# A change to a kernel

A Trainium2 kernel in raw Bass. Each change is traced through the code before it is run; then its result is given, and at the end why.

## The inputs

From the reference program:

~~~python
D_MODEL = 1024
BATCH = 1
SEQ = 512
DEPTH = 1
A_HEADS = 8
A_HEAD_DIM = 64
A_WIDTH = A_HEADS * A_HEAD_DIM
IDX_HEADS = 8
IDX_DIM = 32
TOPK_MAX = 256
DSA_BLOCK = 64
S5_WIDTH = 512
S5_GROUP = 16
S5_GROUPS = S5_WIDTH // S5_GROUP
S5_STATE = 64
DT_MIN = 0.001
DT_MAX = 0.1
GLA_HEADS = 4
GLA_DK = 64
GLA_DV = 128
GLA_QK = GLA_HEADS * GLA_DK
GLA_VW = GLA_HEADS * GLA_DV
GLA_RANK = 16
GLA_TAU = 16.0
GLA_CHUNK = 64
N_BRANCH = 3
BRANCH_WIDTH = 512
D_FF = 2816
CONV_W = 3
EPS = 1e-6
IN_SPLITS = (A_WIDTH, A_WIDTH, A_WIDTH,
             IDX_HEADS * IDX_DIM, IDX_DIM, IDX_HEADS,
             S5_WIDTH,
             GLA_QK, GLA_QK, GLA_VW, GLA_VW,
             GLA_RANK,
             N_BRANCH * D_MODEL)
D_IN = sum(IN_SPLITS)
kernel_name = 'hybrid_gated_dsa_s5_gla_trunk'
~~~

The reference program's inputs, by name, type and shape:

~~~text
x: float32 [1, 512, 1024]
c: float32 [1, 1024]
mix_mod_w: float32 [1, 1024, 3072]
mix_mod_b: float32 [1, 3072]
mix_pre_g: float32 [1, 1024]
mix_post_g: float32 [1, 1024]
w_in: float32 [1, 1024, 6968]
s5_lam_re: float32 [1, 32, 64]
s5_lam_im: float32 [1, 32, 64]
s5_log_dt: float32 [1, 32]
s5_b_re: float32 [1, 32, 64, 16]
s5_b_im: float32 [1, 32, 64, 16]
s5_c_re: float32 [1, 32, 16, 64]
s5_c_im: float32 [1, 32, 16, 64]
s5_d: float32 [1, 512]
s5_w_glu: float32 [1, 512, 1024]
gla_w_gate: float32 [1, 16, 256]
gla_b_gate: float32 [1, 256]
gla_norm_g: float32 [1, 4, 128]
w_branch: float32 [1, 3, 512, 1024]
w_out: float32 [1, 1024, 1024]
ffn_mod_w: float32 [1, 1024, 3072]
ffn_mod_b: float32 [1, 3072]
ffn_pre_g: float32 [1, 1024]
ffn_post_g: float32 [1, 1024]
ffn_w_up: float32 [1, 1024, 5632]
ffn_conv_w: float32 [1, 3, 5632]
ffn_conv_b: float32 [1, 5632]
ffn_w_down: float32 [1, 2816, 1024]
~~~

## The kernel

This version passes the check below. Parts that the changes do not touch are left out, as marked.

~~~python
from contextlib import ExitStack
import math
import concourse.bass as bass
from concourse import mybir
F32 = mybir.dt.float32
F32R = mybir.dt.float32r
U32 = mybir.dt.uint32
ALU = mybir.AluOpType
ACT = mybir.ActivationFunctionType
AX = mybir.AxisListType
P = 128
T = 512
D = 1024
NT = T // P
NK = D // P
HA, DH = 8, 64
HI, DI = 8, 32
TOPK = min(256, T // 4)
BW = 512
NB = BW // P
NBR = 3
SG, SP_, SN = 32, 16, 64
GP = SG // 2
L = P // SP_
NM = T // L
GH, GDK, GDV, GC = 4, 64, 128, 64
NC = T // GC
RANK = 16
TAU = 16.0
FF = 2816
NF = FF // P
EPS = 1e-6
# ... lines 33 to 37 left out
V_MB, V_PRE, V_POST, V_C, V_SD, V_GB, V_GN, V_FMB, V_FPRE, V_FPOST = 0, 24, 32, 40, 48, 52, 54, 58, 82, 90
V_CW, V_CB, V_LR, V_LI, V_N = 98, 230, 274, 290, 306
RING = 3
SW = 256
def count_up(parts):
    at, n = {}, 0
    for name, uses in parts:
        at[name] = n
        n += uses
    return at
SLAB = count_up([("mod", 8), ("iq", 1), ("u", 2), ("q", 2), ("k", 2), ("v", 2), ("gq", 1), ("gk", 1),
# ... lines 49 to 64 stand in the diff
        self.eng, self.sem, self.n = eng, sem, 0
    def do(self, ins):
        ins.then_inc(self.sem, 1)
        self.n += 1
    def settle(self):
        self.eng.wait_ge(self.sem, self.n)
def trunk_kernel(nc, x, c, mix_mod_w, mix_mod_b, mix_pre_g, mix_post_g, w_in, s5_lam_re, s5_lam_im, s5_log_dt,
# ... lines 72 to 75 left out
    with ctx:
        def sb(name, shape, dt=F32):
            return ctx.enter_context(nc.sbuf_tensor(name, shape, dt))
        def sem(name):
            return ctx.enter_context(nc.semaphore(name))
        def sems(name, n):
            return [sem(f"{name}{i}") for i in range(n)]
        with ExitStack() as early:
# ... lines 84 to 86 left out
            ys = region(early, "ys", [P, NBR, NB, T])
            hT = region(early, "hT", [P, NK, T])
# ... lines 89 to 94 left out
            a_v = region(early, "a_v", [P, 2048])[:, :]
            mb = region(early, "mb", [P, NT, T])
            a_idx = region(early, "a_idx", [P, 2048])[:, :]
        w_lo = sb("w_lo", [P, RING, NK * SW], F32R)
        ys_lo = sb("ys_lo", [P, NBR, NB, T], F32R)
        h_lo = sb("h_lo", [P, NK, T], F32R)
        m_lo = sb("m_lo", [P, NK, T], F32R)
        m_hi = sb("m_hi", [P, NK, T], F32R)
        fmod_slab = sb("fmod_slab", [P, NK, SW])
        ys_hi0 = sb("ys_hi0", [P, NB, T], F32R)
# ... lines 105 to 108 left out
        ys_hi1 = sb("ys_hi1", [P, NB, T], F32R)
        ys_hi2 = sb("ys_hi2", [P, NB, T], F32R)
        h_hi = sb("h_hi", [P, NK, T], F32R)
        ys_hi = (ys_hi0, ys_hi1, ys_hi2)
# ... lines 113 to 115 left out
        vT = sb("vT", [P, V_N])
        ident = sb("ident", [P, P])
        wide = sb("wide", [P, (L - 1) * SP_ + P])
        mean = sb("mean", [P, P])
        chunkmask = sb("chunkmask", [P, P])
        csil = sb("csil", [P, NK])
        mod = sb("mod", [P, 24])
        fmod = sb("fmod", [P, 24])
# ... lines 124 to 128 left out
        stat = sb("stat", [P, 64])
        amax = sb("amax", [P, NT, HA])
# ... lines 131 to 137 left out
        gemv = sb("gemv", [P, 2, SW])
        bank = [ctx.enter_context(nc.psum_tensor(f"bank{i}", [P, 512], F32)) for i in range(8)]
        x_keep = nc.dram_tensor("x_keep", (P, NK, T), F32).ap()
# ... lines 141 to 170 left out
        gq, gk, cum, e1 = (tiles(a_w1[:, 1024 * i:1024 * i + 1024], 2) for i in range(4))
        e2, e3 = (tiles(a_w1t[:, 1024 * i:1024 * i + 1024], 2) for i in range(2))
        ktok = a_w1t[:, 2048:3072].rearrange("p (a d) -> p a d", a=NT)
        tail = tiles(a_w1t[:, 3072:4096], 2)
        gv, sr, og = tiles(a_ub, NT), tiles(a_w2, GH), tiles(a_u, NT)
        sprev = ys[:, 2].rearrange("p a t -> p (a t)").rearrange("p (a c e) -> p a c e", a=2, c=NC)
        gatt = a_tmp.rearrange("p (h t q) -> p h t q", h=GH, t=NT)
        keep, osq = a_s5[:, 0:512], a_s5[:, 512:1024]
        logit, prob = tiles(a_idx[:, 0:1024], 2), tiles(a_wk[:, 0:1024], 2)
# ... lines 180 to 185 stand in the diff
        cb, gl = tiles(a_k, 4), tiles(a_v[:, 0:1024], 2)
        xo = arena[:, 0:NT * D].rearrange("p (t d) -> p t d", t=NT)
        slab_in = sems("slab_in", RING)
        slab_used = sem("slab_used")
# ... lines 190 to 196 stand in the diff
        fmod_in, modg_in = sem("fmod_in"), sem("modg_in")
        fmod_used = sem("fmod_used")
        mod_k, gemv_k = sem("mod_k"), sem("gemv_k")
        acc_done = sem("acc_done")
        acc_out = sems("acc_out", 4)
        side_done = sem("side_done")
        side_out = sems("side_out", 3)
        slow_done = sem("slow_done")
        slow_out = sem("slow_out")
        vstep, astep, gstep = sem("vstep"), sem("astep"), sem("gstep")
        x_in, vec_in, c_in, b_in, dt_in, small_in = (sem(n) for n in (
            "x_in", "vec_in", "c_in", "b_in", "dt_in", "small_in"))
        x_kept, x_back, u_store, ub_in, y_store, y_in, out_st = (sem(n) for n in (
# ... lines 210 to 225 left out
        p_ready = sem("p_ready")
        r_sig = sem("r_sig")
        f_abs, f_exp, f_cum, f_tail = sem("f_abs"), sem("f_exp"), sem("f_cum"), sem("f_tail")
        g_zero, g_dec, g_k = sem("g_zero"), sem("g_dec"), sem("g_k")
        carried = sem("carried")
        o_sum, o_root, o_inv, o_norm = sem("o_sum"), sem("o_root"), sem("o_inv"), sem("o_norm")
# ... lines 232 to 236 left out
        def acc(n):
            return bank[n % 4]
        def side(n):
            return bank[4 + n % 3]
        slow = bank[7]
        def acc_read(eng, n):
            eng.wait_ge(acc_done, n + 1)
        def acc_copied(eng, n):
            eng.wait_ge(acc_out[n % 4], n // 4 + 1)
        def side_read(eng, n):
            eng.wait_ge(side_done, n + 1)
        def side_copied(eng, n):
            eng.wait_ge(side_out[n % 3], n // 3 + 1)
        def slow_read(eng, n):
            eng.wait_ge(slow_done, n + 1)
# ... lines 252 to 259 left out
        def rows(w):
            return w.rearrange("(k p) n -> p k n", p=P)
# ... lines 262 to 264 left out
        def o_part(b):
            return og[:, 2 * (b // 2):2 * (b // 2) + 2, :].rearrange("p t (h d e) -> p t d h e", h=2, d=2)[:, :, b % 2]
        @block.sync
        def _(sp):
            def load(s, view, src):
                if s >= RING:
                    sp.wait_ge(slab_used, s - RING + 1)
                sp.dma_start(view, src).then_inc(slab_in[s % RING], 16)
# ... lines 273 to 279 left out
            slabs("mod", mix_mod_w[0], 0, 8)
            slabs("iq", win, C_IQ, 1)
            slabs("u", win, C_U, 2)
            slabs("q", win, C_AQ, 2)
            slabs("k", win, C_AK, 2)
            half_slabs("v", win, C_AV)
            slabs("gq", win, C_GQ, 1)
            slabs("gk", win, C_GK, 1)
            half_slabs("gv", win, C_GV)
# ... lines 289 to 296 stand in the diff
                    jj, i = step // NBR, step % NBR
                    for m, (w, kt, col) in enumerate(((win, NK, C_GL + D * i), (w_branch[0, i], NB, 0))):
                        s = SLAB["merge"] + 2 * step + m
                        sp.wait_ge(slab_used, it * 12 + (s - RING + 1 - 12))
                        sp.dma_start(slab_k(s)[:, 0:kt, :], rows(w[:, bass.ds(it * (2 * SW) + (col + SW * (jj - 2)), SW)])
                                     ).then_inc(slab_in[s % RING], 16)
                    sp.wait_ge(fmod_used, it * 6 + (step - 5))
                    sp.dma_start(fmod_slab[:, :, :], rows(ffn_mod_w[0][:, bass.ds(it * (6 * SW) + SW * (step - 6), SW)])
                                 ).then_inc(fmod_in, 16)
            slabs("out", w_out[0], 0, 4)
            up = ffn_w_up[0]
            with sp.Fori(0, 3) as it:
                for m in range(6):
                    s, half, pair = SLAB["up"] + m, m % 2, m // 2
                    at = sp.snap(it * (3 * SW) + (FF * half + SW * pair))
                    free = sp.snap(it * 6 + (s - RING + 1))
                    sp.wait_ge(slab_used, free)
                    sp.dma_start(slab_k(s), rows(up[:, bass.ds(at, SW)])).then_inc(slab_in[s % RING], 16)
            for m in range(18, 22):
                s, col = SLAB["up"] + m, FF * (m % 2) + SW * (m // 2)
# ... lines 317 to 320 left out
            for n in range(8):
                acc_copied(sp, ACC["xo"] + n)
                tok, col = slice(P * (n % NT), P * (n % NT) + P), slice(BW * (n // NT), BW * (n // NT) + BW)
# ... lines 324 to 326 left out
        def _(pool):
# ... lines 328 to 385 left out
            for b in range(4):
                side_copied(pool, SIDE["y"] + b)
            for j in range(L):
                pool.dma_start(y_dram[:, :, j, :].rearrange("g p m -> p g m"),
                               yblk[SP_ * j:SP_ * j + SP_, :, :]).then_inc(y_store, 16)
            pool.wait_ge(y_store, 16 * L)
            pool.dma_start(yback, y_dram.rearrange("(a g) p j m -> (g p) a (j m)", a=NB)).then_inc(y_in, 16)
            pool.memset(a_tmp, 0.0).then_inc(g_zero, 1)
            pool.memset(sprev[:, :, 0, :], 0.0).then_inc(g_zero, 1)
# ... lines 395 to 419 stand in the diff
            for s in range(3):
                pool.tensor_copy(dst[s], cols[:, :, :, 2 * s:2 * s + 2]).then_inc(taps, 1)
            with pool.Fori(1, 3) as it:
                for s in range(3):
                    n = ACC["up"] + 4 * s - 9
                    pool.wait_ge(acc_out[n % 4], it * 3 + (n // 4 + 1))
                    pool.tensor_copy(dst[s], cols[:, :, :, bass.ds(it * 6 + 2 * s, 2)]).then_inc(taps, 1)
            for s in range(2):
                acc_copied(pool, ACC["up"] + 4 * (6 + s) + 3)
                pool.tensor_copy(dst[s], cols[:, :, :, 18 + 2 * s:20 + 2 * s]).then_inc(taps, 1)
        @block.scalar
        def _(act):
            st = Steps(act, astep)
            def copy(dst, src, signal, scale=1.0):
                act.activation(dst, src, ACT.Copy, scale=scale).then_inc(signal, 1)
            def acc_copy(n, dst, src=None, scale=1.0):
                acc_read(act, n)
                copy(dst, acc(n)[:, :] if src is None else src, acc_out[n % 4], scale)
            def side_copy(n, dst, src=None, scale=1.0):
                side_read(act, n)
                copy(dst, side(n)[:, :] if src is None else src, side_out[n % 3], scale)
            def squares(k, src, norm, signal):
                if k >= 2:
                    act.wait_ge(sq_used, (NK - 1) * norm + k - 1)
                act.activation(sq[:, k % 2], src, ACT.Square).then_inc(signal, 1)
            def root(name):
# ... lines 446 to 448 left out
            for v, n in ((mix_mod_b, 24), (mix_pre_g, 8), (mix_post_g, 8), (c, 8), (s5_d, 4), (gla_b_gate, 2),
                         (gla_norm_g, 4), (ffn_mod_b, 24), (ffn_pre_g, 8), (ffn_post_g, 8)):
                src = v[0] if n != 4 or v.shape[-1] != GDV else v[0].rearrange("a b -> (a b)")
# ... lines 452 to 467 left out
            for d in range(2):
                part = slice(SN * d, SN * d + SN)
# ... lines 470 to 542 left out
            for a in range(GH):
                acc_read(act, ACC["gr"] + a)
                act.activation(sr[:, a], acc(ACC["gr"] + a)[:, :], ACT.Sigmoid).then_inc(r_sig, 1)
            for a in range(2):
                n = SIDE["z"] + a
                side_read(act, n)
                act.activation(e1[:, a], side(n)[:, :], ACT.Abs, bias=vT[:, V_GB + a:V_GB + a + 1]).then_inc(f_abs, 1)
            act.wait_ge(f_abs, 2)
            act.activation(e1, e1, ACT.Exp, scale=-1.0).then_inc(f_exp, 1)
            act.wait_ge(f_exp, 1)
            act.activation(e1, e1, ACT.Ln, bias=1.0).then_inc(f_exp, 1)
            for a in range(NB):
                n = ACC["glu"] + 2 * a + 1
                acc_read(act, n)
                if a >= 2:
# ... lines 558 to 568 stand in the diff
                    w = P * (tt + 1)
                    side_copied(act, s_use(i))
                    if i >= 2:
                        side_read(act, pt_use(i - 2))
                    act.activation(prob[:, i % 2, 0:w], logit[:, i % 2, 0:w], ACT.Exp, scale=-1.0,
                                   bias=amax[:, tt, h:h + 1], accum_out=asum[:, tt, h:h + 1]).then_inc(p_ready, 1)
# ... lines 575 to 602 stand in the diff
                    for q in range(2):
                        n = ACC["merge"] + 4 * step + q
                        act.wait_ge(acc_done, it * 24 + (n + 1))
                        act.wait_ge(acc_out[(n - 2) % 4], it * 6 + ((n - 2) // 4 + 1))
                        act.activation(msig[:, q], acc(n)[:, :], ACT.Sigmoid).then_inc(acc_out[n % 4], 1)
                    s = SLAB["merge"] + 2 * step + 2
                    top(s, 12, it)
                    top(s + 1, 12, it, NB)
            act.wait_ge(slab_in[(s + 1) % RING], 16 * ((SLAB["out"] + 1) // RING + 1))
            act.activation(w_hi[:, 1, NB * SW:], ring[:, (s + 1) % RING, NB * SW:], ACT.Copy).then_inc(half_top, 1)
# ... lines 613 to 683 left out
        def _(dve):
# ... lines 685 to 700 left out
            def modulate(part, slab, count, signal, it=0, per=0):
                for k in range(NK):
                    if k == 0:
                        ts(part, slab[:, 0, :], csil[:, 0:1], None, ALU.mult).then_inc(signal, 1)
                    else:
                        dve.wait_ge(signal, it * per + (count + k))
                        stt(part, slab[:, k, :], csil[:, k:k + 1], part, ALU.mult, ALU.add).then_inc(signal, 1)
# ... lines 708 to 725 left out
            S = [sc[:, i, :] for i in range(28)]
# ... lines 727 to 876 left out
            for a in range(NB):
                stt(yback[:, a], tiles(a_u, NB)[:, a], vT[:, V_SD + a:V_SD + a + 1], yback[:, a],
                    ALU.mult, ALU.add).then_inc(yd_ready, 1)
            for a in range(GH):
                n = ACC["gr"] + a
                dve.wait_ge(r_sig, a + 1)
                tt_(sr[:, a], sr[:, a], acc(n)[:, :], ALU.mult).then_inc(acc_out[n % 4], 1)
            for a in range(2):
# ... lines 885 to 887 left out
                ts(cum[:, a], side(n)[:, :], vT[:, V_GB + a:V_GB + a + 1], 0.0, ALU.add, ALU.min
                   ).then_inc(side_out[n % 3], 1)
# ... lines 890 to 895 left out
            for a in range(2):
                dve.tensor_tensor_scan(cum[:, a], keep, cum[:, a], 0.0, ALU.mult, ALU.add).then_inc(f_cum, 1)
            dve.wait_ge(f_cum, 2)
            cc = cum.rearrange("p a t -> p (a t)").rearrange("p (c t) -> p c t", t=GC)
            tt_(tail.rearrange("p a t -> p (a t)").rearrange("p (c t) -> p c t", t=GC),
                cc[:, :, GC - 1:GC].broadcast_to([P, 2 * NC, GC]), cc, ALU.subtract).then_inc(f_tail, 1)
            for a in range(NB):
                n = ACC["glu"] + 2 * a
                acc_copied(dve, n + 1)
# ... lines 905 to 917 stand in the diff
                if i >= 2 and (i - 2) % HA == HA - 1:
                    tt = (i - 2) // HA
                    dve.wait_ge(p_ready, HA * (tt + 1))
                    st.do(dve.reciprocal(asum[:, tt], asum[:, tt]))
                    st.settle()
# ... lines 923 to 986 stand in the diff
                    dve.wait_ge(fmod_in, it * 96 + 16 * (step + 1))
                    n = SIDE["fmod"] + step
                    dve.wait_ge(side_out[(n - 2) % 3], it * 2 + ((n - 2) // 3 + 1))
                    modulate(gemv[:, step % 2], fmod_slab, NK * step, gemv_k, it, 6 * NK)
                    for q in range(2):
                        n = ACC["merge"] + 4 * step + q
                        m = merged[:, bass.ds(it * 4 + (2 * jj + q), 1), :].squeeze(1)
                        dve.wait_ge(acc_done, it * 24 + (n + 3))
                        dve.wait_ge(acc_out[n % 4], it * 6 + (n // 4 + 1))
                        dst = m if i == 0 else mtmp
                        tt_(dst, acc(n + 2)[:, :], msig[:, q], ALU.mult).then_inc(acc_out[(n + 2) % 4], 1)
                        dve.wait_ge(acc_out[(n + 2) % 4], it * 6 + ((n + 2) // 4 + 1))
                        if i:
                            tt_(m, m, mtmp, ALU.add).then_inc(merge_sum, 1)
                            dve.wait_ge(merge_sum, it * 8 + (4 * jj + 2 * (i - 1) + q + 1))
                        if i == 2:
                            hi, lo = (x[:, bass.ds(it * 4 + (2 * jj + q), 1), :].squeeze(1) for x in (m_hi, m_lo))
                            dve.tensor_copy(hi, m).then_inc(m_split, 1)
                            dve.wait_ge(m_split, it * 8 + (4 * jj + 2 * q + 1))
                            tt_(lo, m, hi.bitcast(F32), ALU.subtract).then_inc(m_split, 1)
                        s = SLAB["merge"] + 2 * step + 2 + q
                        rest(s, 12, it, NB if q else NK)
                    n = SIDE["fmod"] + step
                    dve.wait_ge(side_done, it * 6 + (n + 1))
                    stt(fmod[:, bass.ds(it * 12 + 2 * step, 2)], side(n)[:, 0:2], float(D),
                        vT[:, bass.ds(it * 12 + (V_FMB + 2 * step), 2)], ALU.mult, ALU.add).then_inc(side_out[n % 3], 1)
            dve.wait_ge(half_top, 1)
            s = SLAB["out"] + 1
            tt_(w_lo[:, s % RING, NB * SW:], ring[:, s % RING, NB * SW:], w_hi[:, 1, NB * SW:].bitcast(F32), ALU.subtract
                ).then_inc(half_ready, 1)
            rest(SLAB["out"] + 2)
            for j in range(4):
                dve.wait_ge(modg_in, 16 * (j + 1))
                if j < 2:
# ... lines 1021 to 1027 stand in the diff
                side_copied(dve, SIDE["fmod"] + step)
            st.do(tt_(fpost[:, :], fmod[:, 16:24], vT[:, V_FPOST:V_FPOST + NK], ALU.mult))
            stt(fpre[:, :], fmod[:, 8:16], 1.0, vT[:, V_FPRE:V_FPRE + NK], ALU.add, ALU.mult).then_inc(fmod_ready, 1)
            def residual(factor, signal):
                base = st.n
                for k in range(NK + 2):
                    if k < NK:
# ... lines 1035 to 1042 left out
            tt_(post[:, :], mod[:, 16:24], vT[:, V_POST:V_POST + NK], ALU.mult).then_inc(side_out[SIDE["modg"] % 3], 1)
            side_copied(dve, SIDE["modg"])
            inverse_rms(1, SLOW["rms1"])
            dve.wait_ge(x_back, 16)
# ... lines 1047 to 1051 left out
            for k in range(NK):
                tt_(hT[:, k], x1[:, k], rb, ALU.mult).then_inc(hx, 1)
# ... lines 1054 to 1105 left out
        def _(pe):
            def mm(dst, w, moving, start, stop, signal=None, **kw):
                ins = pe.matmul(dst, w, moving, start=start, stop=stop, **kw)
                if signal is not None:
                    ins.then_inc(signal, 1)
            def take(s):
                pe.wait_ge(slab_in[s % RING], 16 * (s // RING + 1))
            def acc_free(n):
                if n >= 4:
                    acc_copied(pe, n - 4)
            def side_free(n):
                if n >= 3:
                    side_copied(pe, n - 3)
# ... lines 1119 to 1123 left out
            def split_tile(n, s, q, moving, kt=NK, ready=None):
                for k in range(kt):
                    if ready is not None:
                        pe.wait_ge(ready, k + 1)
                    for i, (wp, mp) in enumerate(PARTS):
                        w = (w_hi[:, split_no(s) % 2], w_lo[:, s % RING])[wp].rearrange("p (k n) -> p k n", n=SW)
                        first, last = k == i == 0, k == kt - 1 and i == 2
                        mm(acc(n)[:, :], w[:, k, P * q:P * q + P], moving[mp][:, k], first, last,
                           acc_done if last else slab_used if first and q == 0 else None)
# ... lines 1133 to 1149 left out
            def modulate(use, j, part, signal, last):
                for q in range(2):
                    mm(side(use)[:, 2 * j + q:2 * j + q + 1], part[:, P * q:P * q + P], mean[:, 0:1], True, True,
                       side_done if last and q else signal if last or q else None)
# ... lines 1154 to 1224 left out
            for d in range(2):
                n, part = SIDE["lag"] + d, slice(SN * d, SN * d + SN)
# ... lines 1227 to 1238 left out
            for hf in range(2):
                for cc in range(2):
                    n = SIDE["state"] + 2 * hf + cc
                    side_free(n)
                    for g in range(16 * hf, 16 * hf + 16):
                        part = slice(SN * (g % 2), SN * (g % 2) + SN)
                        col = NM * (g // 2 % 8)
# ... lines 1246 to 1252 left out
            for b in range(4):
                n = SIDE["y"] + b
                side_free(n)
                part = slice(SN * (b % 2), SN * (b % 2) + SN)
# ... lines 1257 to 1263 left out
            token_tiles("gv")
# ... lines 1265 to 1270 left out
            for half in range(2):
                take(SLAB["glu"] + half)
            pe.wait_ge(g_ready, NB)
            for a in range(NB):
                for half in range(2):
                    n, s = ACC["glu"] + 2 * a + half, SLAB["glu"] + half
                    acc_free(n)
                    for k in range(NB):
# ... lines 1279 to 1284 stand in the diff
                    part, w = slice(DH * (h % 2), DH * (h % 2) + DH), P * (tt + 1)
                    side_free(n)
                    mm(side(n)[:, 0:w], q_sb[part, h // 2, P * tt:P * tt + P], k_sb[part, h // 2, 0:w], True, True,
                       side_done)
                if 1 <= i <= NT * HA:
                    n = pt_use(i - 1)
                    side_free(n)
                    pe.wait_ge(p_ready, i)
                    for j in range((i - 1) // HA + 1):
                        ins = pe.transpose(side(n)[:, P * j:P * j + P], prob[:, (i - 1) % 2, P * j:P * j + P],
                                           ident[:, :])
                    ins.then_inc(side_done, 1)
                if i >= 2:
                    tt, h = (i - 2) // HA, (i - 2) % HA
                    if h == 0:
                        slow_copied(pe, SLOW["pv"] + tt - 1)
                    side_copied(pe, pt_use(i - 2))
                    for j in range(tt + 1):
# ... lines 1303 to 1308 stand in the diff
                slow_copied(pe, SLOW["pv"] + tt)
# ... lines 1310 to 1381 stand in the diff
                    for q in range(2):
                        mm(side(n)[:, q:q + 1], gemv[:, step % 2, P * q:P * q + P], mean[:, 0:1], True, True,
                           side_done if q else fmod_used)
            pe.wait_ge(m_split, 2 * NK)
            for k in range(NK + 1):
                if k < NK:
                    s = SLAB["out"] + k // 2
# ... lines 1389 to 1399 left out
                if k in (3, 5, 7, 8):
# ... lines 1401 to 1403 left out
                    pe.wait_ge(gemv_k, NK * (12 + j + 1))
# ... lines 1405 to 1427 left out
            for j in range(NF // 2):
# ... lines 1429 to 1431 left out
                for kk in range(2):
                    tok = slice(T * kk, T * kk + T)
# ... lines 1434 to 1477 left out
~~~

## The check

Each version is built for the chip and then run in the instruction-level simulator with its race detector on. The run must end, and the outputs must be finite and agree with the reference within bounds. A version can fail by a data race, a semaphore race, a deadlock, NaN or inf, wrong values, a read of memory that it has not written, or a refusal by the build. The simulator fills memory that was never written with NaN and refuses most reads of bytes that still belong to an earlier tile.

## Change 1, to the kernel above

~~~diff
--- before.py
+++ after.py
@@ -49,16 +49,24 @@
                  ("gv", 2), ("gr", 2), ("glu", 2), ("merge", 24), ("out", 4), ("up", 22), ("down", 11), ("end", 0)])
 PARTS = ((0, 0), (0, 1), (1, 0))
 ACC = count_up([("x", NK), ("iq", 2), ("ik", 1), ("lr", 1), ("iw", 1), ("u", 4), ("q", 4), ("k", 4), ("v", 4),
-                ("gq", 2), ("gk", 2), ("gv", 4), ("gr", 4), ("glu", 8), ("merge", 48), ("out", 8), ("up", 44),
+                ("gq", 2), ("gk", 2), ("gv", 4), ("gr", 4), ("glu", 8), ("kt", 2), ("gatt", 4), ("kv", 4), ("o", 4), ("ot", 4), ("merge", 48), ("out", 8), ("up", 44),
                 ("down", 4), ("xo", 8)])
 SIDE = count_up([("vec", 1), ("mod", 1), ("ctr", 2), ("dots", 24), ("w1", 8), ("lag", 2), ("shift", 8), ("state", 4),
-                 ("y", 4), ("z", 2), ("att", 64), ("ya", 4), ("kt", 2), ("kv", 4), ("gatt", 4),
-                 ("o", 4), ("ot", 4), ("fmod", 12), ("modg", 1), ("down", 3)])
+                 ("y", 4), ("z", 2), ("att", 64), ("ya", 4), ("fmod", 12), ("modg", 1), ("down", 3)])
 SLOW = count_up([("rms0", 1), ("pv", 4), ("rms1", 1), ("rms2", 1), ("down", 1), ("rms3", 1)])
 def s_use(i):
     return SIDE["att"] + max(2 * i - 1, 0)
 def pt_use(i):
     return SIDE["att"] + min(2 * i + 2, 2 * NT * HA - 1)
+PE_GLA = {3: ("kt", 0), 4: ("kt", 1), 6: ("gatt", 0), 7: ("gatt", 1), 8: ("gatt", 2), 9: ("gatt", 3), 11: ("kv", 0),
+          12: ("kv", 1), 20: ("o", 0), 21: ("o", 1), 22: ("o", 2), 23: ("o", 3), 28: ("ot", 0), 29: ("ot", 1),
+          30: ("ot", 2), 31: ("ot", 3)}
+ACT_GLA = {0: ("decay", 0), 4: ("kt", 0), 5: ("kt", 1), 21: ("o", 0), 22: ("o", 1), 23: ("o", 2), 24: ("o", 3),
+           25: ("root", 0)}
+DVE_GLA = {1: ("decay", 0), 8: ("gatt", 0), 9: ("gatt", 1), 10: ("gatt", 2), 11: ("gatt", 3), 12: ("kv", 0),
+           13: ("kv", 1), 14: ("kv", 2), 15: ("kv", 3), 16: ("kv", 4), 17: ("kv", 5), 18: ("kv", 6), 21: ("sum", 0),
+           22: ("sum", 1), 23: ("sum", 2), 24: ("sum", 3), 25: ("inverse", 0), 26: ("norm", 0), 27: ("norm", 1),
+           29: ("out", 0), 30: ("out", 1), 31: ("out", 2), 32: ("out", 3)}
 DOWN_ORDER = (7, 0, 1, 2, 3, 4, 5, 6)
 class Steps:
     def __init__(self, eng, sem):
@@ -180,6 +188,7 @@
         probT = tiles(a_s5[:, 1536:2560], 2)
         ytok = tiles(a_ph, NT)
         merged, x1 = tiles(a_w1, NK), a_w1t[:, 0:4096].rearrange("p (k t) -> p k t", k=NK)
+        modg_slab = a_v.rearrange("p (k n) -> p k n", k=NK)
         msig, mtmp = tiles(a_wk[:, 0:1024], 2), a_wk[:, 1024:1536]
         yT = ys[:, 0:2].rearrange("p b a t -> p (b a) t")
         ff = tiles(arena[:, 0:NF * T], NF)
@@ -190,7 +199,7 @@
         w_top, w_ready = sem("w_top"), sem("w_ready")
         half_top, half_ready = sem("half_top"), sem("half_ready")
         h_top, h_split = sem("h_top"), sem("h_split")
-        y2_top, y2_ready = sem("y2_top"), sem("y2_ready")
+        y_top, y_split = sem("y_top"), sem("y_split")
         m_split = sem("m_split")
         h2_top, h2_ready = sem("h2_top"), sem("h2_ready")
         ff_top, ff_split = sem("ff_top"), sem("ff_split")
@@ -289,8 +298,7 @@
             slabs("gr", win, C_GR, 2)
             for j in range(2):
                 load(SLAB["glu"] + j, slab_k(SLAB["glu"] + j, BW), rows(s5_w_glu[0][:, BW * j:BW * j + BW]))
-            for n in range(SIDE["o"], SIDE["o"] + 4):
-                side_read(sp, n)
+            acc_read(sp, ACC["o"] + 3)
             sp.sem_inc(fmod_used, 1)
             with sp.Fori(1, 3) as it:
                 for step in range(6):
@@ -395,25 +403,26 @@
             st.do(pool.memset(keep, 1.0))
             st.settle()
             pool.memset(keep.rearrange("p (c t) -> p c t", c=NC)[:, :, 0:1], 0.0).then_inc(g_zero, 1)
-            acc_read(pool, ACC["gr"] + GH - 1)
+            acc_copied(pool, ACC["ot"])
+            pool.dma_start(x1, x_keep).then_inc(x_back, 16)
             side_copied(pool, s_use(NT * HA - 1))
-            pool.wait_ge(p_ready, NT * HA)
-            parts = [(hT, h_hi, h_lo), (ys[:, 0], ys_hi0, ys_lo[:, 0]), (ys[:, 1], ys_hi1, ys_lo[:, 1])]
-            for i, (src, hi, lo) in enumerate(parts):
-                if i == 1:
+            slow_read(pool, SLOW["pv"] + NT - 1)
+            for i in range(NBR):
+                if i == 0:
                     for tt in range(NT):
                         side_copied(pool, SIDE["ya"] + tt)
+                if i == 1:
+                    acc_copied(pool, ACC["glu"] + 6)
                 if i == 2:
-                    acc_copied(pool, ACC["glu"] + 6)
-                pool.tensor_copy(hi[:, :, :], src[:, :, :] if i == 0 else src).then_inc(h_top, 1)
-                pool.wait_ge(h_top, i + 1)
-                pool.tensor_tensor(lo[:, :, :] if i == 0 else lo, src[:, :, :] if i == 0 else src,
-                                   hi[:, :, :].bitcast(F32), ALU.subtract).then_inc(h_split, 1)
-            side_copied(pool, SIDE["ot"])
-            pool.dma_start(x1, x_keep).then_inc(x_back, 16)
+                    for h in range(GH):
+                        acc_copied(pool, ACC["ot"] + h)
+                pool.tensor_copy(ys_hi[i][:, :, :], ys[:, i]).then_inc(y_top, 1)
+                pool.wait_ge(y_top, i + 1)
+                pool.tensor_tensor(ys_lo[:, i], ys[:, i], ys_hi[i][:, :, :].bitcast(F32), ALU.subtract
+                                   ).then_inc(y_split, 1)
             for j in range(4):
-                pool.wait_ge(fmod_used, 12 + j + 1)
-                pool.dma_start(fmod_slab[:, :, :], rows(mix_mod_w[0][:, 2 * D + SW * j:2 * D + SW * j + SW])
+                pool.wait_ge(fmod_used, max(13, 12 + j))
+                pool.dma_start((fmod_slab[:, :, :], modg_slab)[j % 2], rows(mix_mod_w[0][:, 2 * D + SW * j:2 * D + SW * j + SW])
                                ).then_inc(modg_in, 16)
             cols = vT[:, V_CW:V_CW + 8 * NF].rearrange("p (j h n) -> p j h n", j=4, h=2)
             dst = [cs[:, s].rearrange("p j (h n) -> p j h n", h=2) for s in range(3)]
@@ -558,11 +567,26 @@
                     acc_copied(act, n - 5)
                 act.activation(msig[:, a % 2], acc(n)[:, :], ACT.Sigmoid).then_inc(acc_out[n % 4], 1)
             acc_copied(act, ACC["glu"] + 6)
-            act.wait_ge(f_cum, 2)
-            act.activation(e1, cum, ACT.Exp, scale=1.0 / TAU).then_inc(g_dec, 1)
-            act.activation(e2, cum, ACT.Exp, scale=-1.0 / TAU).then_inc(g_dec, 1)
-            act.wait_ge(f_tail, 1)
-            act.activation(e3, tail, ACT.Exp, scale=1.0 / TAU).then_inc(g_dec, 1)
+            def gla(part, b):
+                if part == "decay":
+                    act.wait_ge(f_cum, 2)
+                    act.activation(e1, cum, ACT.Exp, scale=1.0 / TAU).then_inc(g_dec, 1)
+                    act.activation(e2, cum, ACT.Exp, scale=-1.0 / TAU).then_inc(g_dec, 1)
+                    act.wait_ge(f_tail, 1)
+                    act.activation(e3, tail, ACT.Exp, scale=1.0 / TAU).then_inc(g_dec, 1)
+                elif part == "kt":
+                    n = ACC["kt"] + b
+                    acc_copy(n, ktok[:, :, P * b:P * b + P], acc(n)[:, :].rearrange("p (t d) -> p t d", t=NT))
+                elif part == "o":
+                    n = ACC["o"] + b
+                    acc_read(act, n)
+                    st.do(act.activation(o_part(b), acc(n)[:, :].rearrange("p (t h e) -> p t h e", t=2, h=2), ACT.Copy))
+                    if b:
+                        act.wait_ge(o_sum, b)
+                    act.activation(osq, acc(n)[:, :], ACT.Square).then_inc(acc_out[n % 4], 1)
+                else:
+                    act.wait_ge(o_sum, NT + 1)
+                    act.activation(stat[:, 16:32], stat[:, 16:32], ACT.Sqrt).then_inc(o_root, 1)
             for i in range(NT * HA + 1):
                 if i < NT * HA:
                     tt, h = i // HA, i % HA
@@ -575,28 +599,21 @@
                 if i >= 1:
                     n, w = pt_use(i - 1), P * ((i - 1) // HA + 1)
                     side_copy(n, probT[:, (i - 1) % 2, 0:w], side(n)[:, 0:w])
+                if i in ACT_GLA:
+                    gla(*ACT_GLA[i])
             for tt in range(NT):
                 n = SIDE["ya"] + tt
                 side_copy(n, ys[:, 0, :, P * tt:P * tt + P], side(n)[:, :].rearrange("p (a q) -> p a q", a=NB))
-            for a in range(2):
-                n = SIDE["kt"] + a
-                side_copy(n, ktok[:, :, P * a:P * a + P], side(n)[:, :].rearrange("p (t d) -> p t d", t=NT))
-            for b in range(4):
-                n = SIDE["o"] + b
-                side_read(act, n)
-                st.do(act.activation(o_part(b), side(n)[:, :].rearrange("p (t h e) -> p t h e", t=2, h=2), ACT.Copy))
-                if b:
-                    act.wait_ge(o_sum, b)
-                act.activation(osq, side(n)[:, :], ACT.Square).then_inc(side_out[n % 3], 1)
-            act.wait_ge(o_sum, NT + 1)
-            act.activation(stat[:, 16:32], stat[:, 16:32], ACT.Sqrt).then_inc(o_root, 1)
             def top(s, per=0, it=0, kt=NK):
                 act.wait_ge(slab_in[s % RING], it * (16 * per // RING) + 16 * (s // RING + 1))
                 if split_no(s) >= 2:
                     act.wait_ge(slab_used, it * per + (s - 1))
                 act.activation(w_hi[:, split_no(s) % 2, 0:kt * SW], ring[:, s % RING, 0:kt * SW], ACT.Copy
                                ).then_inc(w_top, 1)
+            side_copied(act, s_use(NT * HA - 1))
             top(SLAB["merge"])
+            for k in range(NK):
+                copy(h_hi[:, k], hT[:, k], h_top)
             top(SLAB["merge"] + 1, kt=NB)
             with act.Fori(0, 2) as it:
                 for step in range(6):
@@ -905,13 +922,53 @@
                 tt_(ys[:, 1, a].rearrange("p (m j) -> p j m", j=L),
                     acc(n)[:, :].rearrange("p (j m) -> p j m", j=L),
                     msig[:, a % 2].rearrange("p (j m) -> p j m", j=L), ALU.mult).then_inc(acc_out[n % 4], 1)
-            dve.wait_ge(g_dec, 3)
-            for a in range(2):
-                acc_copied(dve, ACC["gq"] + a)
-                acc_copied(dve, ACC["gk"] + a)
-            stt(gq, gq, GDK ** -0.5, e1, ALU.mult, ALU.mult).then_inc(g_k, 1)
-            tt_(e2, gk, e2, ALU.mult).then_inc(g_k, 1)
-            tt_(e3, gk, e3, ALU.mult).then_inc(g_k, 1)
+            def gla(part, b):
+                if part == "decay":
+                    dve.wait_ge(g_dec, 3)
+                    for a in range(2):
+                        acc_copied(dve, ACC["gq"] + a)
+                        acc_copied(dve, ACC["gk"] + a)
+                    stt(gq, gq, GDK ** -0.5, e1, ALU.mult, ALU.mult).then_inc(g_k, 1)
+                    tt_(e2, gk, e2, ALU.mult).then_inc(g_k, 1)
+                    tt_(e3, gk, e3, ALU.mult).then_inc(g_k, 1)
+                elif part == "gatt":
+                    n = ACC["gatt"] + b
+                    acc_read(dve, n)
+                    dve.copy_predicated(gatt[:, b], chunkmask[:, :].bitcast(U32).unsqueeze(1).broadcast_to([P, NT, P]),
+                                        acc(n)[:, :].rearrange("p (t q) -> p t q", t=NT)).then_inc(acc_out[n % 4], 1)
+                elif part == "kv":
+                    for pr in range(2):
+                        n, cl = ACC["kv"] + 2 * pr + b % 2, b // 2
+                        acc_read(dve, n)
+                        if b == NC - 2:
+                            acc_copied(dve, ACC["kv"] + 2 * pr + (b - 1) % 2)
+                        elif b:
+                            dve.wait_ge(carried, 2 * (b - 1) + pr + 1)
+                        ins = stt(sprev[:, pr, b + 1, :], sprev[:, pr, b, :], e1[:, pr, GC * b + GC - 1:GC * b + GC],
+                                  acc(n)[:, GDV * cl:GDV * cl + GDV], ALU.mult, ALU.add)
+                        ins.then_inc(acc_out[n % 4] if b >= NC - 3 else carried, 1)
+                elif part == "sum":
+                    acc_copied(dve, ACC["o"] + b)
+                    dve.tensor_reduce(stat[:, 16 + 4 * b:20 + 4 * b], osq.rearrange("p (h e) -> p h e", h=GH),
+                                      AX.X, ALU.add).then_inc(o_sum, 1)
+                    if b == 3:
+                        dve.wait_ge(o_sum, NT)
+                        ts(stat[:, 16:32], stat[:, 16:32], 1.0 / GDV, EPS, ALU.mult, ALU.add).then_inc(o_sum, 1)
+                elif part == "inverse":
+                    dve.wait_ge(o_root, 1)
+                    dve.reciprocal(stat[:, 16:32], stat[:, 16:32]).then_inc(o_inv, 1)
+                elif part == "norm":
+                    dve.wait_ge(o_inv, 1)
+                    for c in range(2 * b, 2 * b + 2):
+                        for i in range(2):
+                            v, col = o_part(c)[:, i], 16 + 4 * c + 2 * i
+                            tt_(v, v, stat[:, col:col + 2].unsqueeze(2).broadcast_to([P, 2, GDV]), ALU.mult
+                                ).then_inc(o_norm, 1)
+                else:
+                    n = ACC["ot"] + b
+                    acc_read(dve, n)
+                    stt(ys[:, 2, b], acc(n)[:, :], vT[:, V_GN + b:V_GN + b + 1], sr[:, b], ALU.mult, ALU.mult
+                        ).then_inc(acc_out[n % 4], 1)
             dve.wait_ge(mask0_ready, 1)
             dve.wait_ge(mask_ready, NT - 1)
             for i in range(NT * HA + 2):
@@ -923,64 +980,25 @@
                     slow_read(dve, SLOW["pv"] + tt)
                     tt_(ytok[:, tt].rearrange("p (h d) -> p h d", h=HA), slow[:, :].rearrange("p (h d) -> p h d", h=HA),
                         asum[:, tt].unsqueeze(2).broadcast_to([P, HA, DH]), ALU.mult).then_inc(slow_out, 1)
-                if i >= NT * HA:
-                    continue
-                tt, h = i // HA, i % HA
-                w, n = P * (tt + 1), s_use(i)
-                side_read(dve, n)
-                if i >= 2:
-                    dve.wait_ge(p_ready, i - 1)
-                dve.tensor_tensor_reduce(logit[:, i % 2, 0:w], side(n)[:, 0:w], mb[:, tt, 0:w], -(DH ** -0.5), 3.0e38,
-                                         ALU.add, ALU.min, amax[:, tt, h:h + 1]).then_inc(side_out[n % 3], 1)
-            for pr in range(2):
-                side_read(dve, SIDE["kv"] + 2 * pr + 1)
-                for ch in range(NC - 1):
-                    n, cl = SIDE["kv"] + 2 * pr + ch % 2, ch // 2
-                    ins = stt(sprev[:, pr, ch + 1, :], sprev[:, pr, ch, :],
-                              e1[:, pr, GC * ch + GC - 1:GC * ch + GC], side(n)[:, GDV * cl:GDV * cl + GDV],
-                              ALU.mult, ALU.add)
-                    if ch >= NC - 3:
-                        ins.then_inc(side_out[n % 3], 1)
-                        side_copied(dve, n)
-                    else:
-                        st.do(ins)
-                        st.settle()
-            for h in range(GH):
-                n = SIDE["gatt"] + h
-                side_read(dve, n)
-                dve.copy_predicated(gatt[:, h], chunkmask[:, :].bitcast(U32).unsqueeze(1).broadcast_to([P, NT, P]),
-                                    side(n)[:, :].rearrange("p (t q) -> p t q", t=NT)).then_inc(side_out[n % 3], 1)
-            for b in range(4):
-                side_copied(dve, SIDE["o"] + b)
-                dve.tensor_reduce(stat[:, 16 + 4 * b:20 + 4 * b], osq.rearrange("p (h e) -> p h e", h=GH),
-                                  AX.X, ALU.add).then_inc(o_sum, 1)
-            dve.wait_ge(o_sum, NT)
-            ts(stat[:, 16:32], stat[:, 16:32], 1.0 / GDV, EPS, ALU.mult, ALU.add).then_inc(o_sum, 1)
-            dve.wait_ge(o_root, 1)
-            dve.reciprocal(stat[:, 16:32], stat[:, 16:32]).then_inc(o_inv, 1)
-            dve.wait_ge(o_inv, 1)
-            for b in range(4):
-                for i in range(2):
-                    v, col = o_part(b)[:, i], 16 + 4 * b + 2 * i
-                    tt_(v, v, stat[:, col:col + 2].unsqueeze(2).broadcast_to([P, 2, GDV]), ALU.mult).then_inc(o_norm, 1)
+                if i < NT * HA:
+                    tt, h = i // HA, i % HA
+                    w, n = P * (tt + 1), s_use(i)
+                    side_read(dve, n)
+                    if i >= 2:
+                        dve.wait_ge(p_ready, i - 1)
+                    dve.tensor_tensor_reduce(logit[:, i % 2, 0:w], side(n)[:, 0:w], mb[:, tt, 0:w], -(DH ** -0.5),
+                                             3.0e38, ALU.add, ALU.min, amax[:, tt, h:h + 1]).then_inc(side_out[n % 3], 1)
+                if i in DVE_GLA:
+                    gla(*DVE_GLA[i])
             def rest(s, per=0, it=0, kt=NK):
                 dve.wait_ge(w_top, it * per + (split_no(s) + 1))
                 tt_(w_lo[:, s % RING, 0:kt * SW], ring[:, s % RING, 0:kt * SW],
                     w_hi[:, split_no(s) % 2, 0:kt * SW].bitcast(F32), ALU.subtract).then_inc(w_ready, 1)
-            slow_read(dve, SLOW["pv"] + NT - 1)
-            for h in range(GH):
-                n = SIDE["ot"] + h
-                side_read(dve, n)
-                stt(ys[:, 2, h], side(n)[:, :], vT[:, V_GN + h:V_GN + h + 1], sr[:, h], ALU.mult, ALU.mult
-                    ).then_inc(side_out[n % 3], 1)
             rest(SLAB["merge"])
+            for k in range(NK):
+                dve.wait_ge(h_top, k + 1)
+                tt_(h_lo[:, k], hT[:, k], h_hi[:, k].bitcast(F32), ALU.subtract).then_inc(h_split, 1)
             rest(SLAB["merge"] + 1, kt=NB)
-            for h in range(GH):
-                side_copied(dve, SIDE["ot"] + h)
-                dve.tensor_copy(ys_hi2[:, h], ys[:, 2, h]).then_inc(y2_top, 1)
-            for h in range(GH):
-                dve.wait_ge(y2_top, h + 1)
-                tt_(ys_lo[:, 2, h], ys[:, 2, h], ys_hi2[:, h].bitcast(F32), ALU.subtract).then_inc(y2_ready, 1)
             with dve.Fori(0, 2) as it:
                 for step in range(6):
                     jj, i = step // NBR, step % NBR
@@ -1021,7 +1039,7 @@
                     side_copied(dve, SIDE["fmod"] + 10 + j)
                 else:
                     dve.wait_ge(fmod_used, 12 + j)
-                modulate(gemv[:, j % 2], fmod_slab, NK * (12 + j), gemv_k)
+                modulate(gemv[:, j % 2], (fmod_slab, modg_slab)[j % 2], NK * (12 + j), gemv_k)
                 if j == 1:
                     rest(SLAB["out"] + 3)
             for step in range(9, 12):
@@ -1279,6 +1297,60 @@
                         mm(acc(n)[:, :], slab_k(s, BW)[:, k, P * a:P * a + P], yback[:, k], k == 0, k == NB - 1,
                            acc_done if k == NB - 1 else slab_used if k == 0 and a == 0 and half == 0
                            else slab_used if k == 0 and a == NB - 1 and half == 1 else None)
+            def gla(part, b):
+                if part == "kt":
+                    n = ACC["kt"] + b
+                    acc_free(n)
+                    pe.wait_ge(g_k, 3)
+                    for tt in range(NT):
+                        ins = pe.transpose(acc(n)[:, P * tt:P * tt + P], e3[:, b, P * tt:P * tt + P], ident[:, :])
+                    ins.then_inc(acc_done, 1)
+                elif part == "gatt":
+                    n, half = ACC["gatt"] + b, slice(GDK * (b % 2), GDK * (b % 2) + GDK)
+                    acc_free(n)
+                    for tt in range(NT):
+                        tok = slice(P * tt, P * tt + P)
+                        mm(acc(n)[:, tok], e2[half, b // 2, tok], gq[half, b // 2, tok], True, True,
+                           acc_done if tt == NT - 1 else None)
+                elif part == "kv":
+                    acc_copied(pe, ACC["kt"] + b)
+                    for hf in range(2):
+                        n, rws = ACC["kv"] + 2 * b + hf, slice(GC * hf, GC * hf + GC)
+                        acc_free(n)
+                        for cl in range(4 - hf):
+                            ch = 2 * cl + hf
+                            for d in range(2):
+                                half = slice(GDK * d, GDK * d + GDK)
+                                mm(acc(n)[half, GDV * cl:GDV * cl + GDV],
+                                   ktok[rws, ch // 2, P * b + GDK * d:P * b + GDK * d + GDK],
+                                   gv[rws, ch // 2, GDV * (2 * b + d):GDV * (2 * b + d) + GDV], True, True,
+                                   acc_done if cl == 3 - hf and d else None)
+                elif part == "o":
+                    n, half = ACC["o"] + b, slice(GDK * (b % 2), GDK * (b % 2) + GDK)
+                    if b == 0:
+                        for h in range(GH):
+                            acc_copied(pe, ACC["gatt"] + h)
+                        for kv in range(4):
+                            acc_copied(pe, ACC["kv"] + kv)
+                    acc_free(n)
+                    for i in range(4):
+                        tt, h = 2 * (b // 2) + i // 2, b % 2 + 2 * (i % 2)
+                        col = slice(GDV * i, GDV * i + GDV)
+                        mm(acc(n)[:, col], gatt[:, h, tt, :], gv[:, tt, GDV * h:GDV * h + GDV], True, False,
+                           skip_group_check=True)
+                        for hf in range(2):
+                            ch = 2 * tt + hf
+                            if ch:
+                                mm(acc(n)[GC * hf:GC * hf + GC, col], gq[half, h // 2, GC * ch:GC * ch + GC],
+                                   sprev[half, h // 2, ch, :], False, True,
+                                   acc_done if i == 3 and hf else None, skip_group_check=True)
+                else:
+                    n = ACC["ot"] + b
+                    acc_free(n)
+                    pe.wait_ge(o_norm, 8)
+                    for tt in range(NT):
+                        ins = pe.transpose(acc(n)[:, P * tt:P * tt + P], og[:, tt, GDV * b:GDV * b + GDV], ident[:, :])
+                    ins.then_inc(acc_done, 1)
             for i in range(NT * HA + 2):
                 if i < NT * HA:
                     n, tt, h = s_use(i), i // HA, i % HA
@@ -1303,6 +1375,8 @@
                         mm(slow[:, DH * h:DH * h + DH], probT[:, i % 2, P * j:P * j + P],
                            v_sb[:, j, DH * h:DH * h + DH], j == 0, j == tt,
                            slow_done if h == HA - 1 and j == tt else None)
+                if i in PE_GLA:
+                    gla(*PE_GLA[i])
             for tt in range(NT):
                 n = SIDE["ya"] + tt
                 side_free(n)
@@ -1310,72 +1384,17 @@
                 for a in range(NB):
                     ins = pe.transpose(side(n)[:, P * a:P * a + P], ytok[:, tt, P * a:P * a + P], ident[:, :])
                 ins.then_inc(side_done, 1)
-            pe.wait_ge(g_k, 3)
-            for a in range(2):
-                n = SIDE["kt"] + a
-                side_free(n)
-                for tt in range(NT):
-                    ins = pe.transpose(side(n)[:, P * tt:P * tt + P], e3[:, a, P * tt:P * tt + P], ident[:, :])
-                ins.then_inc(side_done, 1)
-            for pr in range(2):
-                side_copied(pe, SIDE["kt"] + pr)
-                for hf in range(2):
-                    n, rws = SIDE["kv"] + 2 * pr + hf, slice(GC * hf, GC * hf + GC)
-                    side_free(n)
-                    for cl in range(4 - hf):
-                        ch = 2 * cl + hf
-                        for d in range(2):
-                            part = slice(GDK * d, GDK * d + GDK)
-                            mm(side(n)[part, GDV * cl:GDV * cl + GDV],
-                               ktok[rws, ch // 2, P * pr + GDK * d:P * pr + GDK * d + GDK],
-                               gv[rws, ch // 2, GDV * (2 * pr + d):GDV * (2 * pr + d) + GDV], True, True,
-                               side_done if cl == 3 - hf and d else None)
-            for h in range(GH):
-                n, part = SIDE["gatt"] + h, slice(GDK * (h % 2), GDK * (h % 2) + GDK)
-                side_free(n)
-                for tt in range(NT):
-                    tok = slice(P * tt, P * tt + P)
-                    mm(side(n)[:, tok], e2[part, h // 2, tok], gq[part, h // 2, tok], True, True,
-                       side_done if tt == NT - 1 else None)
-            for h in range(GH):
-                side_copied(pe, SIDE["gatt"] + h)
-            for b in range(4):
-                n, part = SIDE["o"] + b, slice(GDK * (b % 2), GDK * (b % 2) + GDK)
-                side_free(n)
-                for i in range(4):
-                    tt, h = 2 * (b // 2) + i // 2, b % 2 + 2 * (i % 2)
-                    col = slice(GDV * i, GDV * i + GDV)
-                    mm(side(n)[:, col], gatt[:, h, tt, :], gv[:, tt, GDV * h:GDV * h + GDV], True, False,
-                       skip_group_check=True)
-                    for hf in range(2):
-                        ch = 2 * tt + hf
-                        if ch:
-                            mm(side(n)[GC * hf:GC * hf + GC, col], gq[part, h // 2, GC * ch:GC * ch + GC],
-                               sprev[part, h // 2, ch, :], False, True,
-                               side_done if i == 3 and hf else None, skip_group_check=True)
-            pe.wait_ge(o_norm, 8)
-            for h in range(GH):
-                n = SIDE["ot"] + h
-                side_free(n)
-                for tt in range(NT):
-                    ins = pe.transpose(side(n)[:, P * tt:P * tt + P], og[:, tt, GDV * h:GDV * h + GDV], ident[:, :])
-                ins.then_inc(side_done, 1)
-            for n in range(SIDE["ya"], SIDE["ya"] + NT):
-                side_copied(pe, n)
-            for n in range(SIDE["ot"], SIDE["ot"] + GH):
-                side_copied(pe, n)
-            acc_copied(pe, ACC["glu"] + 6)
-            pe.wait_ge(h_split, 3)
-            pe.wait_ge(y2_ready, GH)
             with pe.Fori(0, 2) as it:
                 for step in range(6):
                     i, s = step % NBR, SLAB["merge"] + 2 * step
                     for m, moving, kt in ((0, (h_hi, h_lo), NK), (1, (ys_hi[i], ys_lo[:, i]), NB)):
                         pe.wait_ge(w_ready, it * 12 + (split_no(s) + m + 1))
+                        if m:
+                            pe.wait_ge(y_split, i + 1)
                         for q in range(2):
                             n = ACC["merge"] + 4 * step + 2 * m + q
                             pe.wait_ge(acc_out[n % 4], it * 6 + n // 4)
-                            split_tile(n, s + m, q, moving, kt)
+                            split_tile(n, s + m, q, moving, kt, h_split if step == m == q == 0 else None)
                     n = SIDE["fmod"] + step
                     pe.wait_ge(gemv_k, it * (6 * NK) + NK * (step + 1))
                     pe.wait_ge(side_out[n % 3], it * 2 + n // 3)
~~~

### Trace

**Step 1. The diff, hunk by hunk.**
- Tables: 18 GLA uses move from `SIDE` (banks 4 to 6) to `ACC` (banks 0 to 3). `PE_GLA`, `ACT_GLA` and `DVE_GLA` place them in attention trips.
- `modg_slab` is a new view of `a_v`, 2048 floats.
- `y2_top`/`y2_ready` become `y_top`/`y_split`.
- SP: `fmod_used` is started by `acc_read(sp, ACC["o"] + 3)`.
- Pool: `x1` load is earlier, the `ys` split is per branch, the `hT` split is gone, and modg loads alternate `fmod_slab` and `modg_slab` under `max(13, 12 + j)`.
- ACT: decay, kt, o and root move into the loop; `h_hi` copies are added.
- DVE: GLA pieces move into the loop; `h_lo` is added; `ys` branch 2 split is gone; `modulate` takes alternating slabs.
- PE: GLA pieces move into the loop; the merge waits on `y_split` and `h_split`.

**Step 2. Numbering.** In `ACC`, glu is 41 to 48, kt 49, gatt 51, kv 55, o 59, ot 63, merge 67. PE trips 3, 4, 6-9, 11, 12, 20-23 and 28-31 emit exactly that order, so `acc_done >= n + 1` names the right use. For merge, PE asks `acc_out[3] >= 67 // 4 = 16`; bank 3 uses 3 to 63 number 16. In `SIDE`, fmod falls from 142 to 124; both are 1 modulo 3. PE asks `side_out[1] >= 41`; uses 1 to 121 number 41. Both counts agree.

**Step 3. Can the interleaving deadlock?** DVE trip 1 waits `g_dec >= 3`, supplied by ACT at the end of trip 0, which needs only `f_cum`, `f_tail` and the first logits. PE trip 3 then has `g_k >= 3`.
- `gatt` 2 (use 53) needs kt0 copied; ACT does it in trip 4, PE asks in trip 8.
- kv uses 55 and 56 need gatt 0 and 1, from DVE trips 8 and 9; uses 57 and 58 need DVE trips 10 and 11. DVE 11 needs only PE's QK of trip 11, issued before PE's trip 12.
- o at PE trip 20 needs all kv copied, from DVE trips 17 and 18.
- ACT o1 in trip 22 needs `o_sum >= 1`, from DVE trip 21, which needs ACT's o0 in trip 21.
- ACT root in trip 25 needs `o_sum >= 5` from DVE trip 24; DVE inverse in trip 25 needs that root, and DVE has already issued logit 25.
- ot at PE trip 28 needs `o_norm >= 8`, complete after DVE trip 27.

No cycle appears in these trips.

**Step 4. Is the state recurrence ordered?** `carried` rises once per `b` and `pr` for b = 0 to 4, ending at 10. At b = 1 the waits are 1 and 2; at b = 5 they are 9 and 10; at b = 6 the wait is `acc_copied` on the use released at b = 5. Each names its own predecessor, provided the omitted lines do not also raise `carried`. All four banks are released exactly once, at b = 5 and b = 6.

**Step 5. Does `ot` overwrite `sprev` too early?** `sprev` is `ys[:, 2]`, and DVE writes `ys[:, 2, b]` after `acc_read` of ot. PE issues ot after o, and the Trainium skill's TensorE page says matmuls start and complete in program order. The overlap closes there.

**Step 6. Is `x1` loaded over live data?** It covers `e2`, `e3`, `ktok` and `tail`. `acc_copied(pool, ACC["ot"])` follows PE's kt, gatt and kv, and `tail` was read by ACT before `g_dec` reached 3. Those readers are finished.

**Step 7. The splits.** ACT writes `h_hi` after copying all four ya banks; ya needs DVE's trip 33, hence the last pv. DVE waits `h_top >= k + 1`; PE waits `h_split >= k + 1` for the first tile. Pool's branch 0 waits for ya, branch 1 for `glu + 6`, branch 2 for all four ot. PE waits `y_split >= i + 1`. Every moved operand has a writer that comes first. Whether the early `fmod_slab` load overlaps an early region depends on omitted allocation lines.

**Step 8. The modg slabs: are their bytes free?** `fmod_used` gets 1 from SP and 12 from PE, so 13 means all fmod steps were consumed. Pool's waits are j = 0: 13; j = 1: 13; j = 2: 14; j = 3: 15. Slab j = 2 reuses `fmod_slab` after modulate 0, and j = 3 reuses `modg_slab` after modulate 1. For `a_v`, `slow_read(pool, SLOW["pv"] + NT - 1)` puts the last pv matmul first. Reuse of the bytes is guarded.

**Step 9. The modg slabs: does the semaphore identify the load?** Both loads end in `.then_inc(modg_in, 16)`. DVE waits `dve.wait_ge(modg_in, 16 * (j + 1))`.

Formerly load j waited `fmod_used >= 12 + j + 1`, so load 1 needed 14, meaning load 0 had been consumed. One load was in flight at a time and 16 could only be load 0.

Now loads 0 and 1 both pass at 13 and are issued back to back from Pool, with no completion wait between them. Their 32 increments go to one semaphore. DVE's wait for 16 before reading `fmod_slab` can be met by, say, 10 increments of load 0 and 6 of load 1.

Does the shared queue order them? The Trainium skill's DMA page says the sixteen engines finish independently, that two in-flight DMAs sharing a semaphore let such a wait pass early, and that the same queue is not a substitute for a completion wait. So nothing closes it. The pattern repeats: load 2 is released at 14 while load 1 may be outstanding, so the wait for 32 can be met by load 2's increments. By contrast `slab_in` is one semaphore per ring slot.

**Step 10. Anything met before it?** Steps 2 to 7 leave no certain earlier fault in the printed lines. The modg loads come after the merge loop has consumed all fmod steps, so the kernel reaches them. Values may still come out right when load 0 lands first, but a wait that two loads' increments can meet is itself a check failure, and the early read of `fmod_slab` is its consequence.

**Step 11. Weighing.** The interleaving of GLA with attention counts out correctly, and the slab bytes are protected. The double-buffered load kept a single semaphore, which makes `modg_in >= 16` and `modg_in >= 32` ambiguous. The forecast is a semaphore race on `modg_in`, with a resulting data race ranked behind it.

Verdict before the run: it fails with a semaphore race (chance of passing: 17 in 100).

### Result

The version failed with a semaphore race.

~~~text
SemaphoreRace: DVE (I-3156) waits for semaphore $118 modg_in >= 16, which can be met by Pool (I-537) (incremented it to 16) and also by Pool (I-539) (incremented it to 32): on hardware the wait may pass after either.
~~~

## Trying a fix

Step 9 found this fault. DVE I-3156 is the wait for `modg_in >= 16` at j = 0. Pool I-537 is load 0, which brings `modg_in` to 16, and I-539 is load 1, which brings it to 32. Each slab needs its own semaphore.

~~~diff
--- before.py
+++ after.py
@@ -204,5 +204,5 @@
         h2_top, h2_ready = sem("h2_top"), sem("h2_ready")
         ff_top, ff_split = sem("ff_top"), sem("ff_split")
-        fmod_in, modg_in = sem("fmod_in"), sem("modg_in")
+        fmod_in, modg_in = sem("fmod_in"), sems("modg_in", 2)
         fmod_used = sem("fmod_used")
         mod_k, gemv_k = sem("mod_k"), sem("gemv_k")
@@ -424,5 +424,5 @@
                 pool.wait_ge(fmod_used, max(13, 12 + j))
                 pool.dma_start((fmod_slab[:, :, :], modg_slab)[j % 2], rows(mix_mod_w[0][:, 2 * D + SW * j:2 * D + SW * j + SW])
-                               ).then_inc(modg_in, 16)
+                               ).then_inc(modg_in[j % 2], 16)
             cols = vT[:, V_CW:V_CW + 8 * NF].rearrange("p (j h n) -> p j h n", j=4, h=2)
             dst = [cs[:, s].rearrange("p j (h n) -> p j h n", h=2) for s in range(3)]
@@ -1035,5 +1035,5 @@
             rest(SLAB["out"] + 2)
             for j in range(4):
-                dve.wait_ge(modg_in, 16 * (j + 1))
+                dve.wait_ge(modg_in[j % 2], 16 * (j // 2 + 1))
                 if j < 2:
                     side_copied(dve, SIDE["fmod"] + 10 + j)
~~~

Loads 0 and 1 now count on different semaphores. Loads 2 and 3 follow `fmod_used` 14 and 15, hence the DVE waits and reads of loads 0 and 1, so each wait has one source. The waits are 16, 16, 32 and 32. One semaphore is added. The remaining risks are a left-out use of `modg_in` and a hidden overlap of `a_v` or the earlier `x1` load with a tensor allocated after the early regions; neither looks likely. Chance of passing: 79 in 100.

The patched version passed the check.

The run confirms that no wait on `modg_in` is ambiguous any longer; the patched version was not run on a chip. The patch cures the fault and gives up nothing: loads 0 and 1 may still be in flight together. "Each slab needs its own semaphore" is too strong, since a completion wait between loads would also do, at the cost of that overlap. That `fmod_used` 14 and 15 follow the reads rests on left-out PE lines.

## Why change 1 failed

The Trainium skill's DMA page decides it: the engines finish independently, two in-flight DMAs on one semaphore can pass a wait before the first has landed, and a shared queue does not order them. Before the change, `fmod_used, 12 + j + 1` held load 1 at 14, after load 0 was consumed. A chip could read a partly landed `fmod_slab` (not run).

The trace in hindsight. Step 9 decided it, and its count of 13, 13, 14, 15 from step 8 recounts correctly. One statement is false: step 3, "DVE 11 needs only PE's QK of trip 11". That trip also waits for `p_ready >= 10` and for gatt 3, which PE issues in trip 9. Both come earlier, so the no-cycle result stands.

Step 8 rested on left-out lines for where `v_sb` lies and which signal PE's `modulate` gets; steps 4 and 7 marked their own unseen lines. The patched version differs only in the semaphores and passes, which settles these doubts for the simulator alone. The data race ranked second in step 11, the early read of `fmod_slab`, is gone there too.

To carry over. When a second buffer lets two DMA loads be in flight together, check whether their completion counts share one semaphore. A wait value that was unambiguous with one load outstanding may no longer name its load.
